# A change to a kernel

A Trainium2 kernel in raw Bass. Each change is traced through the code before it is run; then its result is given, and at the end why.

## The inputs

From the reference program:

~~~python
D_MODEL = 1024
BATCH = 1
SEQ = 256
DEPTH = 1
DEC_BATCH = 8
DEC_SEQ = 1
PAST_LEN = 1024
PAGE_SIZE = 128
GDN_HEADS = 8
GDN_DK = 64
GDN_DV = 64
GDN_CONV = 4
GDN_CHUNK = 64
GDN_QKV = 2 * GDN_HEADS * GDN_DK + GDN_HEADS * GDN_DV
DSA_HEADS = 8
DSA_KV_HEADS = 4
DSA_DH = 64
IDX_HEADS = 4
IDX_DIM = 64
TOPK_MAX = 256
Q_BLOCK = 128
MEM_LEN = 256
MEM_HEADS = 4
MEM_DH = 128
N_BRANCH = 3
BRANCH_W = 512
N_EXPERTS = 32
TOP_K = 4
D_FF = 1024
SWIGLU_LIMIT = 7.0
SWIGLU_ALPHA = 1.702
MOE_BLOCK = 128
EPS = 1e-6
SPLITS = (GDN_QKV, GDN_HEADS * GDN_DV, GDN_HEADS, GDN_HEADS,
          DSA_HEADS * DSA_DH, DSA_KV_HEADS * DSA_DH, DSA_KV_HEADS * DSA_DH,
          IDX_HEADS * IDX_DIM, IDX_DIM, IDX_HEADS,
          MEM_HEADS * MEM_DH, N_BRANCH * D_MODEL)
D_IN = sum(SPLITS)
kernel_name = "hybrid_gdn_dsa_mem_moe_step"
F32 = jnp.float32
gather_rows = jax.vmap(_rows)
~~~

The reference program's inputs, by name, type and shape:

~~~text
x_prompt: float32 [1, 256, 1024]
x_sample: float32 [8, 1, 1024]
cache_k: float32 [1, 80, 128, 4, 64]
cache_v: float32 [1, 80, 128, 4, 64]
cache_k_idx: float32 [1, 80, 128, 64]
cache_mem_k: float32 [1, 8, 256, 4, 128]
cache_mem_v: float32 [1, 8, 256, 4, 128]
state_gdn: float32 [1, 8, 8, 64, 64]
state_conv: float32 [1, 8, 3, 1536]
page_table: int32 [8, 8]
mem_prompt: float32 [1, 256, 1024]
norm_attn: float32 [1, 1024]
w_in: float32 [1, 1024, 6996]
conv_w: float32 [1, 4, 1536]
gdn_a_log: float32 [1, 8]
gdn_dt_bias: float32 [1, 8]
gdn_norm: float32 [1, 64]
norm_mem: float32 [1, 1024]
w_mem_kv: float32 [1, 1024, 1024]
w_branch: float32 [1, 3, 512, 1024]
w_out: float32 [1, 1024, 1024]
norm_ffn: float32 [1, 1024]
w_router: float32 [1, 1024, 32]
b_router: float32 [1, 32]
w_gate_up: float32 [1, 32, 1024, 2048]
b_gate_up: float32 [1, 32, 2048]
w_down: float32 [1, 32, 1024, 1024]
b_down: float32 [1, 32, 1024]
norm_final: float32 [1024]
~~~

## The kernel

This version passes the check below. Parts that the changes do not touch are left out, as marked.

~~~python
from contextlib import ExitStack
import concourse.bass as bass
from concourse import mybir
F32 = mybir.dt.float32
I32 = mybir.dt.int32
ALU = mybir.AluOpType
ACT = mybir.ActivationFunctionType
AX = mybir.AxisListType.X
P = 128
D = 1024
KD = D // P
NP, NS = 256, 8
NT = NP + NS
TOK = [(0, P), (P, P), (NP, NS)]
PAST, PAGE, NPAGES, NPOOL = 1024, 128, 8, 80
L = PAST + 1
NEG = -1e30
TAKEN = -3e38
# ... lines 19 to 26 stand in the diff
C_QKV, C_Z, C_B, C_A, C_DQ, C_DK, C_IQ, C_IK, C_IW, C_MQ, C_G = (
    0, 1536, 2048, 2056, 2064, 2576, 3088, 3344, 3408, 3412, 3924)
# ... lines 29 to 34 left out
RING_END = CHUNKS * 2048
PT0 = RING_END
HT0 = PT0 + NTILES * NT
# ... lines 38 to 43 stand in the diff
        ("sv_ps", 1), ("xT_ps", 8), ("memT_ps", 8), ("sidx_scores", 1), ("iw_ps", 1), ("sc8_ps", 1),
        ("iscore_ps", 2), ("mkT_ps", 4), ("tok_ps", 3), ("PTm_ps", 1), ("smv_step", 8),
        ("s64_ps", 1), ("PT64_ps", 1), ("sv_step", 8), ("cstate_ps", 1), ("crow_ps", 1),
# ... lines 47 to 53 stand in the diff
        ("smk_ready", 16), ("sm_exp", 1), ("sk_ready", 32), ("sa_exp", 1), ("csig_ready", 12),
        ("softplus_ready", 1), ("qksq_ready", 8), ("qkroot_ready", 8), ("eG_ready", 1),
        ("EG_ready", 4), ("gam_ready", 2), ("osq_ready", 4), ("oroot_ready", 4), ("root2_ready", 3),
        ("h2T_ready", 8), ("pexp_ready", 3), ("root3_ready", 3),
# ... lines 58 to 77 left out
def program(nc, x_prompt, x_sample, cache_k, cache_v, cache_k_idx, cache_mem_k, cache_mem_v,
# ... lines 79 to 84 left out
    with ctx:
        A = ctx.enter_context(nc.sbuf_tensor("arena", [P, ARENA], F32))
        def sb(name, cols, dt=F32):
            return ctx.enter_context(nc.sbuf_tensor(name, [P, cols], dt))
        sems = {}
        def S(name):
            if name in SHARED:
                name = SHARED[name][0]
            if name not in sems:
                sems[name] = ctx.enter_context(nc.semaphore(name))
            return sems[name]
        def after(name, count):
            return S(name), SHARED[name][1] + count
        def area(at, *shape):
            n = 1
            for s in shape:
                n *= s
            v = A[:, at:at + n]
            if len(shape) == 2:
                v = v.rearrange("p (a b) -> p a b", a=shape[0])
            if len(shape) == 3:
                v = v.rearrange("p (a b c) -> p a b c", a=shape[0], b=shape[1])
            return v
        bank = [ctx.enter_context(nc.psum_tensor(f"bank{i}", [P, 512], F32)) for i in range(8)]
        ident = sb("ident", P)
        blockones = sb("blockones", P)
        ones = sb("ones", P)
        before = sb("before", P)
# ... lines 113 to 115 left out
        strict = sb("strict", 64)
        level = sb("level", 6 * 64)
        headsel = sb("headsel", 512)
        seq64 = sb("seq64", 64)
# ... lines 120 to 126 stand in the diff
        svec = area(KT0, P)
        svT = sb("svT", 64)
        gnorm = sb("gnorm", 1)
        alog = sb("alog", 2)
# ... lines 131 to 185 left out
        X = area(Z0 + 7168, 2, 512)
# ... lines 187 to 206 left out
        acc = area(Z0 + 2112, 3, 1024)
        sgate = area(Z0 + 5184, 2, NT)
        gmul = area(Z0 + 5712, 2, NT)
# ... lines 210 to 237 stand in the diff
        npass = sb("npass", 4, I32)
        cntf = sb("cntf", 8)
        ring = area(0, CHUNKS, 2048)
        block = ctx.enter_context(nc.Block())
        def w_cols(w, c0, n):
            return w.rearrange("(k p) n -> p k n", p=P)[:, :, c0:c0 + n]
        pieces = [("idx", w_cols(w_in[0], C_IQ, 324), 324), ("dkv", w_cols(w_in[0], C_DK, 512), 512),
                  ("dq", w_cols(w_in[0], C_DQ, 512), 512), ("mq", w_cols(w_in[0], C_MQ, 512), 512),
                  ("mkw", w_cols(w_mem_kv[0], 0, 512), 512), ("mvw", w_cols(w_mem_kv[0], 512, 512), 512),
# ... lines 247 to 254 stand in the diff
            i = index[name]
            w = pieces[i][2]
# ... lines 257 to 259 left out
        def wait_piece(eng, name):
            i = index[name]
            eng.wait_ge(S(f"slot{i % RING_SLOTS}_loaded"), 16 * (i // RING_SLOTS + 1))
# ... lines 263 to 274 left out
        def wait_unit(eng, n):
            per = 16 * NPAGES
            got = sum(32 if units[m][0][0] == "m" else per for m in range(n % 3, n + 1, 3))
            eng.wait_ge(S(f"kv{n % 3}_loaded"), got)
# ... lines 279 to 298 left out
        def _(sp):
            sp.dma_start(xraw[:, 0:2, :], x_prompt[0].rearrange("(a p) d -> p a d", p=P)).then_inc(S("x_loaded"), 16)
            sp.dma_start(xraw[0:NS, 2, :], x_sample.rearrange("b o d -> (b o) d")).then_inc(S("x_loaded"), 16)
            sp.dma_start(memraw, mem_prompt[0].rearrange("(a p) d -> p a d", p=P)).then_inc(S("x_loaded"), 16)
            for i, (name, src, w) in enumerate(pieces):
                if i >= RING_SLOTS:
                    old = pieces[i - RING_SLOTS][0]
                    if old in n_proj:
                        sp.wait_ge(S("proj_done"), n_proj[old])
                    else:
                        sp.wait_ge(S("br_ps"), 8 * int(old[-2 if old[0] == "g" else -1]) + (4 if old[0] == "g" and old[-1] == "0" else 8))
                done = S(f"slot{i % RING_SLOTS}_loaded")
                if name[0:2] == "br":
                    src = w_branch[0, int(name[2])]
                    if name != "br1":
                        sp.dma_start(piece_view(name), src.rearrange("(c p) n -> p c n", p=P)).then_inc(done, 16)
                    else:
                        rows = src.rearrange("(t u j d) n -> u d t j n", t=2, u=2, j=2)
                        for u in range(2):
                            for t in range(2):
                                ins = sp.dma_start(piece_view(name)[u * 64:u * 64 + 64, 2 * t:2 * t + 2, :], rows[u][:, t])
# ... lines 320 to 343 stand in the diff
            sp.wait_ge(S("out_written"), 32)
        @block.gpsimd
        def _(pool):
            n = [0]
            def link(ins):
                n[0] += 1
                ins.then_inc(S("pool_done"), 1)
                pool.wait_ge(S("pool_done"), n[0])
# ... lines 352 to 367 left out
            pool.sem_inc(S("ident_ready"), 1)
# ... lines 369 to 405 left out
            pool.sem_inc(S("consts_ready"), 1)
# ... lines 407 to 434 left out
            pool.wait_ge(*after("sv_step", NS))
# ... lines 436 to 453 left out
            pool.dma_start(acc[:, 0:2, :], x_prompt[0].rearrange("(a p) d -> p a d", p=P)).then_inc(S("xagain_loaded"), 16)
            pool.dma_start(acc[0:NS, 2, :], x_sample.rearrange("b o d -> (b o) d")).then_inc(S("xagain_loaded"), 16)
            pool.dma_start(gffn, norm_ffn[0].partition_broadcast(P)).then_inc(S("moe_small"), 16)
# ... lines 457 to 464 stand in the diff
        def _(act):
            n = [0]
            def link(ins):
                n[0] += 1
                ins.then_inc(S("act_done"), 1)
                act.wait_ge(S("act_done"), n[0])
            def signal(ins, name):
                ins.then_inc(S(name), 1)
# ... lines 473 to 479 left out
            act.sem_inc(S("root_ready"), 1)
# ... lines 481 to 516 left out
            for dst_p, dst_s, t in ((k_prompt, k_sample, ktok), (v_prompt, v_sample, vtok)):
                act.dma_start(dst_p[0, 0].rearrange("(a p) h d -> p a (h d)", p=P), t[:, 0:2, :]).then_inc(S("act_stored"), 16)
                act.dma_start(dst_s[0].rearrange("b o h d -> (b o) (h d)"), t[0:NS, 2, :]).then_inc(S("act_stored"), 16)
            act.dma_start(kidx_prompt[0, 0].rearrange("(a p) d -> p a d", p=P), iktok[:, 0:2, :]).then_inc(S("act_stored"), 16)
            act.dma_start(kidx_sample[0].rearrange("b o d -> (b o) d"), iktok[0:NS, 2, :]).then_inc(S("act_stored"), 16)
# ... lines 522 to 590 left out
            for j, (c0, w) in enumerate(TOK):
                act.wait_ge(*after("x1_ready", 2 * (j + 1)))
                link(act.activation(sqs2[0:w, :], acc[0:w, j, :], ACT.Square, accum_out=ssq[0:w, j:j + 1]))
                signal(act.activation(rinv[0:w, j:j + 1], ssq[0:w, j:j + 1], ACT.Sqrt, bias=eps[0:w, :], scale=1.0 / D), "root2_ready")
            for k in range(KD):
                act.wait_ge(*after("h2T_ps", k + 1))
# ... lines 597 to 621 stand in the diff
                signal(act.activation(rinv[0:w, j:j + 1], ssq[0:w, j:j + 1], ACT.Sqrt, bias=eps[0:w, :], scale=1.0 / D), "root3_ready")
            act.wait_ge(S("act_stored"), 16 * 8)
        @block.tensor
        def _(pe):
            def mm(out, lhsT, rhs, start=True, stop=True, **kw):
                return pe.matmul(out, lhsT, rhs, start=start, stop=stop, **kw)
            def tr(out, in_, m):
                return pe.transpose(out, in_, ident[0:m, 0:m])
            pe.wait_ge(S("ident_ready"), 1)
            pe.wait_ge(S("small_loaded"), 112)
            tr(bank[7][:, 0:64], svec[0:64, :], 64).then_inc(S("sv_ps"), 1)
# ... lines 633 to 709 left out
            for a, (c0, w) in enumerate(TOK):
# ... lines 711 to 715 left out
                tr(bank[7][0:w, 0:64], proj[0:64, IK, c0:c0 + w], 64).then_inc(S("tok_ps"), 1)
# ... lines 717 to 781 left out
            def key_scores(m):
                b, t, hf = m // 4, (m // 2) % 2, m % 2
# ... lines 784 to 786 left out
                mm(bank[6 + hf][0:64, :], QdT[:, b * 2 + t, :], ktbuf[(16 + m) % 3], m < 2, False).then_inc(S("sk_used"), 1)
            for m in range(32):
                b, t, hf = m // 4, (m // 2) % 2, m % 2
# ... lines 790 to 823 left out
            tr(bank[1][0:8, 0:64], pnew[0:64, :], 64).then_inc(S("PT64_ps"), 1)
# ... lines 825 to 877 left out
            for a in range(2):
                for h in range(8):
                    r = slice((h % 2) * 64, (h % 2) * 64 + 64)
                    for nn in range(2):
                        cs = slice(a * P + nn * 64, a * P + nn * 64 + 64)
                        o = slice(nn * 64, nn * 64 + 64)
                        half = slice((h // 2) * 64, (h // 2) * 64 + 64)
# ... lines 885 to 986 left out
            for nb in range(3):
                wait_piece(pe, f"br{nb}")
                wb = piece_view(f"br{nb}")
                for d in range(KD):
                    hf = d // 4
                    if d % 4 == 0:
                        wait_piece(pe, f"g{nb}{hf}")
# ... lines 994 to 1006 left out
            for hf in range(2):
                wait_piece(pe, f"wo{hf}")
# ... lines 1009 to 1015 left out
            for k in range(KD):
                if k >= 4:
                    pe.wait_ge(*after("h2T_ready", k - 3))
                for j, (c0, w) in enumerate(TOK):
# ... lines 1020 to 1033 stand in the diff
            mm(bank[6][:, NE:2 * NE], ones[:, :], sel[:, 0, :], False, True)
            mm(bank[6][0:NS, 2 * NE:3 * NE], before[0:NS, 0:NS], sel[0:NS, 2, :], True, False)
            mm(bank[6][0:NS, 2 * NE:3 * NE], ones[:, 0:NS], sel[:, 0, :], False, False)
            mm(bank[6][0:NS, 2 * NE:3 * NE], ones[:, 0:NS], sel[:, 1, :], False, True)
            mm(bank[6][0:1, 3 * NE:4 * NE], ones[:, 0:1], sel[:, 0, :], True, False)
            mm(bank[6][0:1, 3 * NE:4 * NE], ones[:, 0:1], sel[:, 1, :], False, False)
# ... lines 1040 to 1046 stand in the diff
            for j, (c0, w) in enumerate(TOK):
                for hf in range(2):
                    if i >= 2:
                        pe.wait_ge(*after("bd_added", i - 1))
                    mm(bank[i % 2][0:w, :], probT[0:NE, c0:c0 + w], bdn[0:NE, hf * 512:(hf + 1) * 512]).then_inc(S("bd_ps"), 1)
                    i += 1
# ... lines 1053 to 1106 stand in the diff
            def link(ins):
                n[0] += 1
                ins.then_inc(S("ve_done"), 1)
                ve.wait_ge(S("ve_done"), n[0])
            def signal(ins, name):
                ins.then_inc(S(name), 1)
            def bc(ap, *shape):
                return ap.to_broadcast(list(shape))
# ... lines 1115 to 1125 left out
                signal(ve.tensor_scalar(hT[:, k, :], bank[k][:, 0:NT], svT[:, k:k + 1], None, ALU.mult), "hT_ready")
            for k in range(KD):
# ... lines 1128 to 1134 stand in the diff
            for l in range(6):
                link(ve.tensor_scalar(lv_i[:, :], xc_i[:, :], l, None, ALU.logical_shift_right))
                link(ve.tensor_scalar(level[:, l * 64:(l + 1) * 64], lv_i[:, :], 1, None, ALU.is_equal))
# ... lines 1138 to 1140 left out
            for i in range(4):
                s0 = (i % 2) * 64
                for h in range(2):
                    at = Z0 + 9216 + i
# ... lines 1145 to 1159 left out
            for a in range(2):
                ve.wait_ge(*after("iscore_ps", a + 1))
                for i in range(4):
# ... lines 1163 to 1167 left out
                    if i == 3:
                        ve.sem_inc(S("iscore_read"), 1)
# ... lines 1170 to 1183 left out
            def scale(i):
# ... lines 1185 to 1216 left out
            for h in range(4):
                at = Z0 + 4096 + h * 33
# ... lines 1219 to 1224 left out
            for t in range(2):
                for u in range(2):
                    for j in range(2):
                        at = Z0 + 3072 + t * 64 + 4 * t + 2 * u + j
# ... lines 1229 to 1268 left out
            ve.sem_inc(S("so_read"), 3)
# ... lines 1270 to 1277 left out
            ve.sem_inc(S("crow_ready"), 1)
# ... lines 1279 to 1329 left out
            for a in range(2):
                for w, cols in ((0, Gcols), (1, becols)):
# ... lines 1332 to 1335 left out
                    if w == 0:
# ... lines 1337 to 1339 left out
                        ve.sem_inc(S("row_read"), 1)
                        signal(ve.tensor_tensor(g3, g3, incl[:, :].unsqueeze(1).to_broadcast([P, 8, 64]), ALU.add), "gdiff_ready")
                    else:
# ... lines 1343 to 1345 left out
                        ve.sem_inc(S("row_read"), 1)
# ... lines 1347 to 1460 left out
            for hf in range(2):
                for j, (c0, w) in enumerate(TOK):
                    ve.wait_ge(S("x1_ps"), hf * 3 + j + 1)
                    link(ve.tensor_tensor(acc[0:w, j, hf * 512:(hf + 1) * 512], acc[0:w, j, hf * 512:(hf + 1) * 512],
                                          bank[hf * 3 + j][0:w, :], ALU.add))
            ve.sem_inc(S("x1_ready"), 6)
# ... lines 1467 to 1473 stand in the diff
                ve.wait_ge(*after("logit_ps", 3))
                lg = logit[0:w, j, :]
                link(ve.tensor_tensor(lg, bank[4][0:w, j * NE:(j + 1) * NE], brt[0:w, :], ALU.add))
# ... lines 1477 to 1482 left out
                link(ve.tensor_scalar(cntf[0:w, 5:6], cntf[0:w, 4:5], -1.0, float(TOPK), ALU.mult, ALU.add))
                link(ve.tensor_tensor_scan(cum, ones[0:w, 0:NE], eq, 0.0, ALU.mult, ALU.add))
                link(ve.tensor_scalar(cum, cum, cntf[0:w, 5:6], None, ALU.is_le))
                link(ve.tensor_tensor(eq, eq, cum, ALU.mult))
# ... lines 1487 to 1503 stand in the diff
            link(ve.reduce_sum(cntf[0:1, 6:7], cntf[0:1, 1:MAX_PASSES], AX))
            signal(ve.tensor_scalar(npass[0:1, 0:1], cntf[0:1, 6:7], 1.0, None, ALU.add), "passes_known")
            ve.wait_ge(*after("probT_ps", 1))
            signal(ve.tensor_copy(probT[0:NE, :], bank[7][0:NE, 0:NT]), "probT_ready")
            i = 0
            for j, (c0, w) in enumerate(TOK):
                for hf in range(2):
                    ve.wait_ge(*after("bd_ps", i + 1))
                    signal(ve.tensor_tensor(acc[0:w, j, hf * 512:(hf + 1) * 512], acc[0:w, j, hf * 512:(hf + 1) * 512],
                                            bank[i % 2][0:w, :], ALU.add), "bd_added")
                    i += 1
# ... lines 1515 to 1575 stand in the diff
                ve.wait_ge(*after("root3_ready", j + 1))
                link(ve.reciprocal(rinv[0:w, j:j + 1], rinv[0:w, j:j + 1]))
                signal(ve.scalar_tensor_tensor(out=acc[0:w, j, :], in0=acc[0:w, j, :], scalar=rinv[0:w, j:j + 1], in1=gfin[0:w, :],
# ... lines 1579 to 1602 left out
~~~

## The check

Each version is built for the chip and then run in the instruction-level simulator with its race detector on. The run must end, and the outputs must be finite and agree with the reference within bounds. A version can fail by a data race, a semaphore race, a deadlock, NaN or inf, wrong values, a read of memory that it has not written, or a refusal by the build. The simulator fills memory that was never written with NaN and refuses most reads of bytes that still belong to an earlier tile. The race detector takes semaphore waits and drains, with what follows from them, as order. Queue order serves between TensorE's matmuls and transposes, except in the row-tile case below; on another engine it does not order a compute instruction's write after an earlier compute instruction's read, whatever the distance. It also counts as data races, when nothing orders them, two engines on one PSUM bank and 32-partition quadrant, reads included; two matmuls from different row tiles of one tiling mode into one bank and quadrant; and two Pool instructions in which different Q7 cores both read or both write the same 16 partitions, the cores being counted from each operand's start partition. A wait on an engine's compute instruction covers its earlier compute instructions. Most reads of SBUF or PSUM bytes last written under another tensor's name are refused, padding included.

## Change 1, to the kernel above

~~~diff
--- before.py
+++ after.py
@@ -19,8 +19,9 @@
 EPS = 1e-6
 NE, TOPK, FF = 32, 4, 1024
 SLOTS = 64
-PAIRS = NE // 2
+HALF = FF // 2
 CHUNKS = 12
+DN = CHUNKS - KD
 LIMIT, ALPHA = 7.0, 1.702
 TOP_PROMPT, TOP_SAMPLE = 64, 256
 MAX_PASSES = -(-NT // SLOTS)
@@ -38,6 +39,8 @@
 OT0 = HT0 + KD * NT
 Z0 = OT0 + 12 * NT
 ARENA = Z0 + 12064
+PROB0 = Z0 + 7424
+SCOL0 = PROB0 + 3 * (NE + 1)
 assert KT0 + 1536 <= RING_END
 ORDERS = {
     "te_steps": [
@@ -47,7 +50,7 @@
         ("qksum_ps", 8), ("bg_ps", 1), ("G_ps", 1), ("GT_ps", 1), ("EG_ps", 4), ("BEs_ps", 1),
         ("row_ps", 4), ("kk_ps", 2), ("kvtok_ps", 2), ("ksr_ps", 1), ("uw_ps", 2), ("kS_ps", 1),
         ("vnr_ps", 1), ("outer_ps", 4), ("so_ps", 1), ("osum_ps", 4), ("h2T_ps", 8),
-        ("logit_ps", 3), ("bgu_ps", 1), ("rank_ps", 1), ("probT_ps", 1), ("bd_ps", 6),
+        ("logit_ps", 3), ("rank_ps", 1), ("probT_ps", 1), ("bd_ps", 6),
     ],
     "act_steps": [
         ("root_ready", 1), ("relu32_ready", 3), ("mkT_ready", 4), ("tok_ready", 3),
@@ -120,7 +123,7 @@
         seq64t = sb("seq64t", 8)
         head32 = sb("head32", 32)
         seq32t = sb("seq32t", 8)
-        iota_slot = sb("iota_slot", SLOTS)
+        iota_slot = sb("iota_slot", P)
         eps = sb("eps", 1)
         xc_i, ec_i, lv_i, slot_i = (area(KT0 + 128 + 64 * i, 64).bitcast(I32) for i in range(4))
         ptab = sb("ptab", 64, I32)
@@ -210,28 +213,27 @@
         M0 = PT0
         h2 = area(M0, 3, 1024)
         h2T = area(M0 + 3072, KD, NT)
-        xg = area(M0 + 5184, KD, 128)
-        actT = area(M0 + 6208, 8, 64)
-        gb = area(M0 + 6720, 8, 64)
-        sg = area(M0 + 7232, 8, 64)
-        ub = area(M0 + 7744, 8, 64)
-        yT = area(M0 + 8256, KD, 128)
-        yr = area(M0 + 9280, 1024)
-        Sg = area(M0 + 10304, 3, 2, 64)
-        Sw = area(M0 + 10688, 3, 2, 64)
-        SwT = area(M0 + 11072, NT)
+        xgT = area(M0 + 5184, 4, P)
+        xgs = area(M0 + 5696, HALF)
+        gate = area(M0 + 6208, HALF)
+        up = area(M0 + 6720, HALF)
+        sig = area(M0 + 7232, HALF)
+        actT = area(M0 + 7744, 4, P)
+        yx = area(M0 + 8256, HALF)
+        Sg = area(M0 + 8768, 3, SLOTS)
+        Sw = area(M0 + 8960, 3, P)
+        SwT = area(M0 + 9344, 3 * P)
+        brow = area(M0 + 9728, 2 * FF)
         gffn = area(Z0 + 10540, 1024)
         gfin = area(M0 + 12368, 1024)
         assert M0 + 13392 <= Z0, (M0 + 13392, Z0)
         bdn = area(Z0 + 6400, 1024)
-        bgr = area(Z0 + 7424, 4, 128)
-        bguT = area(Z0 + 7936, 512)
         wr = area(Z0 + 8448, KD, NE)
         brt = area(Z0 + 8704, NE)
         logit = area(Z0 + 8736, 3, NE)
-        prob = area(Z0 + 8832, 3, NE)
+        prob = area(PROB0, 3, NE + 1)
         sel = area(Z0 + 8928, 3, NE)
-        slotcol = area(Z0 + 9024, 3, NE)
+        slotcol = area(SCOL0, 3, NE + 1)
         probT = area(Z0 + 9120, NT)
         rt = area(Z0 + 9384, 4, NE)
         sqs2 = area(Z0 + 9512, 1024)
@@ -247,8 +249,8 @@
                   ("q", w_cols(w_in[0], 0, 512), 512), ("k", w_cols(w_in[0], 512, 512), 512),
                   ("v", w_cols(w_in[0], 1024, 512), 512), ("z", w_cols(w_in[0], C_Z, 528), 528)]
         for n in range(3):
-            gate = [(f"g{n}{hf}", w_cols(w_in[0], C_G + n * D + hf * 512, 512), 512) for hf in range(2)]
-            pieces += [gate[0], (f"br{n}", None, None), gate[1]]
+            gates = [(f"g{n}{hf}", w_cols(w_in[0], C_G + n * D + hf * 512, 512), 512) for hf in range(2)]
+            pieces += [gates[0], (f"br{n}", None, None), gates[1]]
         pieces += [("wo0", w_cols(w_out[0], 0, 512), 512), ("wo1", w_cols(w_out[0], 512, 512), 512)]
         index = {name: i for i, (name, _, _) in enumerate(pieces)}
         def piece_view(name):
@@ -320,24 +322,35 @@
                                 ins.then_inc(S("br1_part") if (u, t) != (1, 1) else done, 16)
                 else:
                     sp.dma_start(piece_view(name), src).then_inc(done, 16)
+            def load_gate_up(v, e):
+                for j in range(KD):
+                    sp.wait_ge(S("gu_free"), v * KD + (j + 1))
+                    sp.dma_start(ring[:, j, :], w_gate_up[0, bass.DynSlice(e, 1), j * P:(j + 1) * P, :]
+                                 .rearrange("o p n -> (o p) n")).then_inc(S(f"chunk{j}_loaded"), 16)
+                sp.wait_ge(S("bias_ps"), v + 1)
+                sp.dma_start(brow[0:1, :], b_gate_up[0, bass.DynSlice(e, 1)]).then_inc(S("brow_loaded"), 16)
+            def load_down(v, e):
+                for j in range(DN):
+                    sp.wait_ge(S("dn_free"), v * DN + (j + 1))
+                    r0 = j * 2 * P
+                    sp.dma_start(ring[:, KD + j, :].rearrange("p (c n) -> p c n", c=2),
+                                 w_down[0, bass.DynSlice(e, 1), r0:r0 + 2 * P, :]
+                                 .rearrange("o (c p) n -> p (o c) n", p=P)).then_inc(S(f"chunk{KD + j}_loaded"), 16)
             sp.wait_ge(S("x1_ps"), 6)
-            sp.sem_inc(S("ring_free"), CHUNKS)
+            sp.sem_inc(S("gu_free"), KD)
+            sp.sem_inc(S("dn_free"), DN)
+            sp.sem_inc(S("bias_ps"), 1)
             sp.wait_ge(*after("passes_known", 1))
             passes = sp.value_load(npass[0:1, 0:1], min_val=1, max_val=MAX_PASSES)
             with sp.Fori(0, passes) as q:
-                with sp.Fori(0, PAIRS) as p:
-                    for half in range(2):
-                        e = sp.snap(p * 2 + half)
-                        for j in range(CHUNKS):
-                            sp.wait_ge(S("ring_free"), (q * NE + p * 2 + half) * CHUNKS + j + 1)
-                            if j < KD:
-                                sp.dma_start(ring[:, j, :], w_gate_up[0, bass.DynSlice(e, 1), j * P:(j + 1) * P, :]
-                                             .rearrange("o p n -> (o p) n")).then_inc(S(f"chunk{j}_loaded"), 16)
-                            else:
-                                r0 = (j - KD) * 2 * P
-                                sp.dma_start(ring[:, j, :].rearrange("p (c n) -> p c n", c=2),
-                                             w_down[0, bass.DynSlice(e, 1), r0:r0 + 2 * P, :]
-                                             .rearrange("o (c p) n -> p (o c) n", p=P)).then_inc(S(f"chunk{j}_loaded"), 16)
+                v0 = sp.snap(q * NE)
+                load_gate_up(v0, 0)
+                with sp.Fori(0, NE - 1) as e:
+                    v = sp.snap(q * NE + e)
+                    e1 = sp.snap(e + 1)
+                    load_gate_up(v + 1, e1)
+                    load_down(v, e)
+                load_down(v0 + (NE - 1), NE - 1)
             sp.wait_ge(*after("y_ready", 3))
             sp.dma_start(y_prompt[0].rearrange("(a p) d -> p a d", p=P), acc[:, 0:2, :]).then_inc(S("out_written"), 16)
             sp.dma_start(y_sample.rearrange("b o d -> (b o) d"), acc[0:NS, 2, :]).then_inc(S("out_written"), 16)
@@ -457,8 +470,6 @@
             pool.dma_start(brt, b_router[0].partition_broadcast(P)).then_inc(S("moe_small"), 16)
             pool.dma_start(wr, w_router[0].rearrange("(k p) n -> p k n", p=P)).then_inc(S("moe_small"), 16)
             pool.dma_start(bdn[0:NE, :], b_down[0]).then_inc(S("moe_small"), 16)
-            pool.dma_start(bgr, b_gate_up[0].rearrange("e (m c) -> (e m) c", c=P).rearrange("(g r) c -> r g c", r=P))\
-                .then_inc(S("moe_small"), 16)
             pool.wait_ge(S("x1_ps"), 6)
             pool.dma_start(gfin, norm_final.partition_broadcast(P)).then_inc(S("gfin_loaded"), 16)
         @block.scalar
@@ -597,25 +608,41 @@
                 signal(act.activation(h2T[:, k, :], bank[k % 4][:, 0:NT], ACT.Copy), "h2T_ready")
             for j, (c0, w) in enumerate(TOK):
                 act.wait_ge(S("lmax_ready"), j + 1)
-                signal(act.activation(prob[0:w, j, :], logit[0:w, j, :], ACT.Exp, bias=cntf[0:w, j:j + 1]), "pexp_ready")
+                signal(act.activation(prob[0:w, j, 0:NE], logit[0:w, j, :], ACT.Exp, bias=cntf[0:w, j:j + 1]), "pexp_ready")
             act.wait_ge(*after("passes_known", 1))
             passes = act.value_load(npass[0:1, 0:1], min_val=1, max_val=MAX_PASSES)
+            act.sem_inc(S("xgT_ready"), 1)
+            def rows_out(g):
+                act.wait_ge(S("xg_ps"), g + 1)
+                act.activation(xgs, bank[0][:, :], ACT.Copy).then_inc(S("xgs_ready"), 1)
+            def columns_out(g):
+                act.wait_ge(S("xgT_ps"), g + 1)
+                act.activation(xgT, bank[1][:, :].rearrange("p (a b) -> p a b", a=4), ACT.Copy).then_inc(S("xgT_ready"), 1)
+            def sigmoid(v):
+                act.wait_ge(S("gate_clipped"), v + 1)
+                act.activation(sig, gate, ACT.Sigmoid, scale=ALPHA).then_inc(S("moe_sig"), 1)
+            def act_out(v):
+                act.wait_ge(S("actT_ps"), v + 1)
+                act.activation(actT, bank[5][:, :].rearrange("p (a b) -> p a b", a=4), ACT.Copy).then_inc(S("actT_ready"), 1)
+            def y_out(v):
+                act.wait_ge(S("dn_free"), v * DN + 2 * DN)
+                act.activation(yx, bank[4][:, :], ACT.Copy).then_inc(S("yx_ready"), 1)
             with act.Fori(0, passes) as q:
-                with act.Fori(0, PAIRS) as p:
-                    it = q * PAIRS + p
-                    act.wait_ge(S("xg_ps"), it + 1)
-                    for j in range(2):
-                        act.activation(xg[:, 4 * j:4 * j + 4, :], bank[j][:, :].rearrange("p (a b) -> p a b", a=4), ACT.Copy)\
-                            .then_inc(S("xg_ready"), 1)
-                    for half in range(2):
-                        act.wait_ge(S("gate_clipped"), it * 2 + half + 1)
-                        act.activation(sg, gb, ACT.Sigmoid, scale=ALPHA).then_inc(S("moe_sig"), 1)
-                        act.wait_ge(S("ring_free"), (it * 2 + half + 2) * CHUNKS)
-                        act.activation(yT[:, :, half * 64:half * 64 + 64],
-                                       bank[4][:, :].rearrange("p (a b) -> p a b", a=8), ACT.Copy).then_inc(S("yT_ready"), 1)
-                    act.wait_ge(S("y_ps"), it + 1)
-                    for j in range(2):
-                        act.activation(yr[:, j * 512:(j + 1) * 512], bank[j][:, :], ACT.Copy).then_inc(S("yr_ready"), 1)
+                v0, g0 = act.snap(q * NE), act.snap(q * (NE + 1))
+                rows_out(g0)
+                columns_out(g0)
+                rows_out(g0 + 1)
+                sigmoid(v0)
+                columns_out(g0 + 1)
+                with act.Fori(0, NE - 1) as e:
+                    v, g = act.snap(q * NE + e), act.snap(q * (NE + 1) + e)
+                    act_out(v)
+                    rows_out(g + 2)
+                    sigmoid(v + 1)
+                    columns_out(g + 2)
+                    y_out(v)
+                act_out(v0 + (NE - 1))
+                y_out(v0 + (NE - 1))
             for j, (c0, w) in enumerate(TOK):
                 act.wait_ge(*after("acc_final", 1))
                 link(act.activation(sqs2[0:w, :], acc[0:w, j, :], ACT.Square, accum_out=ssq[0:w, j:j + 1]))
@@ -1020,14 +1047,11 @@
                     last = tr(bank[k % 4][:, c0:c0 + w], h2[0:w, j, k * P:(k + 1) * P], w)
                 last.then_inc(S("h2T_ps"), 1)
             pe.wait_ge(*after("h2T_ready", KD))
-            pe.wait_ge(S("moe_small"), 16 * 5)
+            pe.wait_ge(S("moe_small"), 16 * 4)
             for j, (c0, w) in enumerate(TOK):
                 for k in range(KD):
                     last = mm(bank[4][0:w, j * NE:(j + 1) * NE], h2T[:, k, c0:c0 + w], wr[:, k, :], k == 0, k == KD - 1)
                 last.then_inc(S("logit_ps"), 1)
-            for g in range(4):
-                last = tr(bank[5][:, g * P:(g + 1) * P], bgr[:, g, :], P)
-            last.then_inc(S("bgu_ps"), 1)
             pe.wait_ge(S("sel_ready"), 3)
             mm(bank[6][:, 0:NE], before[:, :], sel[:, 0, :])
             mm(bank[6][:, NE:2 * NE], before[:, :], sel[:, 1, :], True, False)
@@ -1040,7 +1064,7 @@
             mm(bank[6][0:1, 3 * NE:4 * NE], ones[0:NS, 0:1], sel[0:NS, 2, :], False, True).then_inc(S("rank_ps"), 1)
             pe.wait_ge(S("prob_ready"), 3)
             for j, (c0, w) in enumerate(TOK):
-                last = tr(bank[7][0:NE, c0:c0 + w], prob[0:w, j, :], w)
+                last = tr(bank[7][0:NE, c0:c0 + w], prob[0:w, j, 0:NE], w)
             last.then_inc(S("probT_ps"), 1)
             pe.wait_ge(*after("probT_ready", 1))
             i = 0
@@ -1053,54 +1077,89 @@
             pe.wait_ge(*after("bd_added", 6))
             pe.wait_ge(*after("passes_known", 1))
             passes = pe.value_load(npass[0:1, 0:1], min_val=1, max_val=MAX_PASSES)
+            pe.sem_inc(S("SwT_ps"), 1)
+            half_rows = (slice(0, SLOTS), slice(SLOTS, P))
+            def gather(g):
+                pe.wait_ge(S("Sg_ready"), g + 1)
+                for j, (c0, w) in enumerate(TOK):
+                    for hf in range(2):
+                        last = mm(bank[0][half_rows[hf], :], Sg[0:w, j, :], h2[0:w, j, hf * HALF:(hf + 1) * HALF], j == 0, j == 2)
+                last.then_inc(S("xg_ps"), 1)
+            def transpose_tokens(g):
+                pe.wait_ge(S("xgs_ready"), g + 1)
+                pe.wait_ge(S("xgT_ready"), g + 1)
+                for j in range(4):
+                    last = tr(bank[1][:, j * P:(j + 1) * P], xgs[:, j * P:(j + 1) * P], P)
+                last.then_inc(S("xgT_ps"), 1)
+            def gate_up(v, g, between):
+                pe.wait_ge(S("xgT_ready"), g + 2)
+                pe.wait_ge(S("brow_loaded"), (v + 1) * 16)
+                quarters = [(m // 2, m % 2, m * HALF) for m in range(4)]
+                for gu, hf, c0 in quarters:
+                    last = mm(bank[2 + gu][half_rows[hf], :], ones[0:1, 0:SLOTS], brow[0:1, c0:c0 + HALF], True, False)
+                last.then_inc(S("bias_ps"), 1)
+                for k in range(KD):
+                    pe.wait_ge(S(f"chunk{k}_loaded"), (v + 1) * 16)
+                    for gu, hf, c0 in quarters:
+                        last = mm(bank[2 + gu][half_rows[hf], :], xgT[:, k % 4, (k // 4) * SLOTS:(k // 4 + 1) * SLOTS],
+                                  ring[:, k, c0:c0 + HALF], False, k == KD - 1)
+                    last.then_inc(S("gu_free"), 1)
+                    if k in between:
+                        between[k]()
+            def transpose_act(v):
+                pe.wait_ge(S("act_ready"), v + 1)
+                pe.wait_ge(S("SwT_ready"), v + 1)
+                for j in range(4):
+                    last = tr(bank[5][:, j * P:(j + 1) * P], gate[:, j * P:(j + 1) * P], P)
+                last.then_inc(S("actT_ps"), 1)
+            def transpose_choice(v):
+                pe.wait_ge(S("Sw_ready"), v + 1)
+                pe.wait_ge(S("actT_ready"), v + 1)
+                for j, (c0, w) in enumerate(TOK):
+                    last = tr(bank[5][:, c0:c0 + w], Sw[0:w, j, :], w)
+                last.then_inc(S("SwT_ps"), 1)
+            def down(v):
+                pe.wait_ge(S("actT_ready"), v + 1)
+                pe.wait_ge(S("yx_ready"), v + 1)
+                for k in range(KD):
+                    if k % 2 == 0:
+                        pe.wait_ge(S(f"chunk{KD + k // 2}_loaded"), (v + 1) * 16)
+                    for hf in range(2):
+                        c0 = (k % 2) * D + hf * HALF
+                        last = mm(bank[4][half_rows[hf], :], actT[:, k % 4, (k // 4) * SLOTS:(k // 4 + 1) * SLOTS],
+                                  ring[:, KD + k // 2, c0:c0 + HALF], k == 0, k == KD - 1)
+                    if k % 2 == 1:
+                        last.then_inc(S("dn_free"), 1)
+            def spread(v, j):
+                c0 = TOK[j][0]
+                if j == 0:
+                    pe.wait_ge(S("yx_ready"), v + 1)
+                    pe.wait_ge(S("SwT_ready"), v + 1)
+                pe.wait_ge(S("y_added"), v * 6 + (2 * j + 1))
+                for hf in range(2):
+                    mm(bank[6 + hf][:, :], SwT[half_rows[hf], c0:c0 + P], yx[half_rows[hf], :]).then_inc(S("add_ps"), 1)
             with pe.Fori(0, passes) as q:
-                with pe.Fori(0, PAIRS) as p:
-                    it = pe.snap(q * PAIRS + p)
-                    pe.wait_ge(S("slots_built"), it + 1)
-                    pe.wait_ge(S("yr_ready"), it * 2)
-                    for d in range(KD):
-                        for j, (c0, w) in enumerate(TOK):
-                            last = mm(bank[d // 4][:, (d % 4) * P:(d % 4 + 1) * P], h2[0:w, j, d * P:(d + 1) * P],
-                                      Sg[0:w, j, :, :].rearrange("p a b -> p (a b)"), j == 0, j == 2)
-                    last.then_inc(S("xg_ps"), 1)
-                    pe.wait_ge(S("SwT_ready"), it)
-                    for j, (c0, w) in enumerate(TOK):
-                        last = tr(bank[5][:, c0:c0 + w], Sw[0:w, j, :, :].rearrange("p a b -> p (a b)"), w)
-                    last.then_inc(S("SwT_ps"), 1)
-                    pe.wait_ge(S("xg_ready"), it * 2 + 2)
-                    for half in range(2):
-                        loaded = pe.snap((it * 2 + half + 1) * 16)
-                        pe.wait_ge(S("act_ready"), it * 2 + half)
-                        for k in range(KD):
-                            pe.wait_ge(S(f"chunk{k}_loaded"), loaded)
-                            for m in range(16):
-                                last = mm(bank[2 + m // 8][:, (m % 8) * 64:(m % 8) * 64 + 64],
-                                          ring[:, k, m * P:(m + 1) * P], xg[:, k, half * 64:half * 64 + 64],
-                                          k == 0 and m % 8 == 0, k == KD - 1, skip_group_check=True)
-                            last.then_inc(S("ring_free"), 1)
-                        pe.wait_ge(S("act_ready"), it * 2 + half + 1)
-                        pe.wait_ge(S("yT_ready"), it * 2 + half)
-                        for m in range(8):
-                            if m % 2 == 0:
-                                pe.wait_ge(S(f"chunk{KD + m // 2}_loaded"), loaded)
-                            for d in range(KD):
-                                last = mm(bank[4][:, d * 64:(d + 1) * 64],
-                                          ring[:, KD + m // 2, (m % 2) * D + d * P:(m % 2) * D + (d + 1) * P],
-                                          actT[:, m, :], m == 0 and d == 0, m == 7, skip_group_check=True)
-                            if m % 2 == 1:
-                                last.then_inc(S("ring_free"), 1)
-                    pe.wait_ge(S("yT_ready"), it * 2 + 2)
-                    for d in range(KD):
-                        last = tr(bank[d // 4][:, (d % 4) * P:(d % 4 + 1) * P], yT[:, d, :], P)
-                    last.then_inc(S("y_ps"), 1)
-                    pe.wait_ge(S("yr_ready"), it * 2 + 2)
-                    pe.wait_ge(S("SwT_ready"), it + 1)
-                    i = 0
-                    for j, (c0, w) in enumerate(TOK):
-                        for hf in range(2):
-                            pe.wait_ge(S("y_added"), it * 6 + max(i - 1, 0))
-                            mm(bank[6 + i % 2][0:w, :], SwT[:, c0:c0 + w], yr[:, hf * 512:(hf + 1) * 512]).then_inc(S("add_ps"), 1)
-                            i += 1
+                v0, g0 = pe.snap(q * NE), pe.snap(q * (NE + 1))
+                gather(g0)
+                transpose_tokens(g0)
+                gate_up(v0, g0, {6: lambda: gather(g0 + 1)})
+                transpose_tokens(g0 + 1)
+                with pe.Fori(0, NE - 1) as e:
+                    v, g = pe.snap(q * NE + e), pe.snap(q * (NE + 1) + e)
+                    transpose_act(v)
+                    gate_up(v + 1, g + 1, {0: lambda: spread(v, 0), 1: lambda: spread(v, 1), 2: lambda: spread(v, 2),
+                                           4: lambda: transpose_choice(v), 6: lambda: gather(g + 2)})
+                    transpose_tokens(g + 2)
+                    down(v)
+                last_v = v0 + (NE - 1)
+                transpose_act(last_v)
+                for j in range(3):
+                    spread(last_v, j)
+                transpose_choice(last_v)
+                down(last_v)
+            last_v = pe.snap(passes * NE)
+            for j in range(3):
+                spread(last_v, j)
         @block.vector
         def _(ve):
             n = [0]
@@ -1128,7 +1187,8 @@
                 ve.wait_ge(*after("memT_ps", k + 1))
                 signal(ve.tensor_scalar(memT[:, k, :], bank[k][:, 0:NP], svT[:, 8 + k:9 + k], None, ALU.mult), "memT_ready")
             ve.wait_ge(S("consts_ready"), 1)
-            link(ve.tensor_copy(iota_slot[:, :], slot_i[:, :]))
+            link(ve.tensor_copy(iota_slot[:, 0:SLOTS], slot_i[:, :]))
+            link(ve.tensor_copy(iota_slot[:, SLOTS:P], slot_i[:, :]))
             ve.wait_ge(S("consts_ready"), 1)
             link(ve.tensor_scalar(ec_i[:, :], ec_i[:, :], 63, None, ALU.bitwise_and))
             link(ve.tensor_tensor(xc_i[:, :], xc_i[:, :], ec_i[:, :], ALU.bitwise_xor))
@@ -1467,7 +1527,7 @@
             for j, (c0, w) in enumerate(TOK):
                 ve.wait_ge(*after("root2_ready", j + 1))
                 link(ve.reciprocal(rinv[0:w, j:j + 1], rinv[0:w, j:j + 1]))
-                ve.wait_ge(S("moe_small"), 16 * 5)
+                ve.wait_ge(S("moe_small"), 16 * 4)
                 signal(ve.scalar_tensor_tensor(out=h2[0:w, j, :], in0=acc[0:w, j, :], scalar=rinv[0:w, j:j + 1], in1=gffn[0:w, :],
                                                op0=ALU.mult, op1=ALU.mult), "h2_ready")
             for j, (c0, w) in enumerate(TOK):
@@ -1487,17 +1547,15 @@
                 signal(ve.tensor_tensor(sel[0:w, j, :], gt, eq, ALU.add), "sel_ready")
                 ve.wait_ge(S("sel_ready"), j + 1)
                 ve.wait_ge(*after("pexp_ready", j + 1))
-                link(ve.tensor_tensor(prob[0:w, j, :], prob[0:w, j, :], sel[0:w, j, :], ALU.mult))
-                link(ve.reduce_sum(cntf[0:w, 6:7], prob[0:w, j, :], AX))
+                link(ve.tensor_tensor(prob[0:w, j, 0:NE], prob[0:w, j, 0:NE], sel[0:w, j, :], ALU.mult))
+                link(ve.reduce_sum(cntf[0:w, 6:7], prob[0:w, j, 0:NE], AX))
                 link(ve.reciprocal(cntf[0:w, 7:8], cntf[0:w, 6:7]))
-                signal(ve.tensor_scalar(prob[0:w, j, :], prob[0:w, j, :], cntf[0:w, 7:8], None, ALU.mult), "prob_ready")
-            ve.wait_ge(*after("bgu_ps", 1))
-            link(ve.tensor_copy(bguT, bank[5][:, :]))
+                signal(ve.tensor_scalar(prob[0:w, j, 0:NE], prob[0:w, j, 0:NE], cntf[0:w, 7:8], None, ALU.mult), "prob_ready")
             ve.wait_ge(*after("rank_ps", 1))
             for j, (c0, w) in enumerate(TOK):
-                link(ve.tensor_scalar(slotcol[0:w, j, :], bank[6][0:w, j * NE:(j + 1) * NE], 1.0, None, ALU.add))
-                link(ve.tensor_tensor(slotcol[0:w, j, :], slotcol[0:w, j, :], sel[0:w, j, :], ALU.mult))
-                link(ve.tensor_scalar(slotcol[0:w, j, :], slotcol[0:w, j, :], -1.0, None, ALU.add))
+                link(ve.tensor_scalar(slotcol[0:w, j, 0:NE], bank[6][0:w, j * NE:(j + 1) * NE], 1.0, None, ALU.add))
+                link(ve.tensor_tensor(slotcol[0:w, j, 0:NE], slotcol[0:w, j, 0:NE], sel[0:w, j, :], ALU.mult))
+                link(ve.tensor_scalar(slotcol[0:w, j, 0:NE], slotcol[0:w, j, 0:NE], -1.0, None, ALU.add))
             link(ve.reduce_max(cntf[0:1, 0:1], bank[6][0:1, 3 * NE:4 * NE], AX))
             for m in range(1, MAX_PASSES):
                 link(ve.tensor_scalar(cntf[0:1, m:m + 1], cntf[0:1, 0:1], float(m * SLOTS), None, ALU.is_gt))
@@ -1515,61 +1573,84 @@
             ve.wait_ge(*after("bd_added", 6))
             ve.wait_ge(*after("passes_known", 1))
             passes = ve.value_load(npass[0:1, 0:1], min_val=1, max_val=MAX_PASSES)
+            link(ve.memset(prob[:, :, NE:NE + 1], 0.0))
+            link(ve.memset(slotcol[:, :, NE:NE + 1], -1.0))
+            link(ve.memset(yx, 0.0))
+            ve.memset(SwT, 0.0).then_inc(S("SwT_ready"), 1)
+            ve.sem_inc(S("yx_ready"), 1)
+            ve.sem_inc(S("y_added"), 1)
+            tiles_of = ((slice(0, 2), P), (slice(2, 3), NS))
+            def column(at, j, w, e):
+                nj = j.stop - j.start
+                return A[0:w, bass.DynSlice(e + (at + j.start * (NE + 1)), nj, NE + 1 if nj > 1 else 1)]
+            def choice(e):
+                for j, w in tiles_of:
+                    nj = j.stop - j.start
+                    ve.tensor_tensor(Sg[0:w, j, :], iota_slot[0:w, 0:SLOTS].unsqueeze(1).to_broadcast([w, nj, SLOTS]),
+                                     bc(column(SCOL0, j, w, e).unsqueeze(2), w, nj, SLOTS), ALU.is_equal).then_inc(S("Sg_step"), 1)
+            def choice_ready(g):
+                ve.wait_ge(S("Sg_step"), g * 2 + 2)
+                ve.sem_inc(S("Sg_ready"), 1)
+            def weighted_choice(v, e):
+                ve.wait_ge(S("SwT_ps"), v + 1)
+                for j, w in tiles_of:
+                    nj = j.stop - j.start
+                    ve.tensor_tensor(Sw[0:w, j, :], iota_slot[0:w, :].unsqueeze(1).to_broadcast([w, nj, P]),
+                                     bc(column(SCOL0, j, w, e).unsqueeze(2), w, nj, P), ALU.is_equal).then_inc(S("Sw_step"), 1)
+                ve.wait_ge(S("Sw_step"), v * 4 + 2)
+                for j, w in tiles_of:
+                    nj = j.stop - j.start
+                    ve.tensor_tensor(Sw[0:w, j, :], Sw[0:w, j, :], bc(column(PROB0, j, w, e).unsqueeze(2), w, nj, P), ALU.mult)\
+                        .then_inc(S("Sw_step"), 1)
+                ve.wait_ge(S("Sw_step"), v * 4 + 4)
+                ve.sem_inc(S("Sw_ready"), 1)
+            def SwT_out(v):
+                ve.wait_ge(S("SwT_ps"), v + 2)
+                ve.tensor_copy(SwT[:, 0:NT], bank[5][:, 0:NT]).then_inc(S("SwT_ready"), 1)
+            def activation(v):
+                ve.wait_ge(S("gu_free"), v * KD + 2 * KD)
+                ve.tensor_scalar(gate, bank[2][:, :], LIMIT, None, ALU.min).then_inc(S("gate_clipped"), 1)
+                ve.tensor_scalar(up, bank[3][:, :], LIMIT, -LIMIT, ALU.min, ALU.max).then_inc(S("up_clipped"), 1)
+                ve.wait_ge(S("up_clipped"), v + 1)
+                ve.wait_ge(S("moe_sig"), v + 1)
+                ve.scalar_tensor_tensor(out=gate, in0=up, scalar=1.0, in1=gate, op0=ALU.add, op1=ALU.mult)\
+                    .then_inc(S("gated"), 1)
+                ve.wait_ge(S("gated"), v + 1)
+                ve.tensor_tensor(gate, gate, sig, ALU.mult).then_inc(S("act_ready"), 1)
+            def add_outputs(v):
+                for j, (c0, w) in enumerate(TOK):
+                    for hf in range(2):
+                        at = acc[0:w, j, hf * HALF:(hf + 1) * HALF]
+                        ve.wait_ge(S("add_ps"), v * 6 + (2 * j + hf + 1))
+                        ve.tensor_tensor(at, at, bank[6 + hf][0:w, :], ALU.add).then_inc(S("y_added"), 1)
             with ve.Fori(0, passes) as q:
-                with ve.Fori(0, PAIRS) as p:
-                    it = ve.snap(q * PAIRS + p)
-                    ve.wait_ge(S("SwT_ps"), it)
-                    for j, w in ((slice(0, 2), P), (slice(2, 3), NS)):
-                        nj = j.stop - j.start
-                        for ee in range(2):
-                            at = Z0 + 9024 + j.start * NE
-                            sc = A[0:w, bass.DynSlice(p * 2 + (at + ee), 1 if nj == 1 else nj, 1 if nj == 1 else NE)]
-                            ve.tensor_tensor(Sg[0:w, j, ee, :], iota_slot[0:w, :].unsqueeze(1).to_broadcast([w, nj, 64]),
-                                             bc(sc.unsqueeze(2), w, nj, 64), ALU.is_equal).then_inc(S("Sg_step"), 1)
-                    ve.wait_ge(S("Sg_step"), it * 4 + 4)
-                    for j, w in ((slice(0, 2), P), (slice(2, 3), NS)):
-                        nj = j.stop - j.start
-                        for ee in range(2):
-                            at = Z0 + 8832 + j.start * NE
-                            pr = A[0:w, bass.DynSlice(p * 2 + (at + ee), 1 if nj == 1 else nj, 1 if nj == 1 else NE)]
-                            ve.tensor_tensor(Sw[0:w, j, ee, :], Sg[0:w, j, ee, :], bc(pr.unsqueeze(2), w, nj, 64), ALU.mult)\
-                                .then_inc(S("Sw_step"), 1)
-                    ve.wait_ge(S("Sw_step"), it * 4 + 4)
-                    ve.sem_inc(S("slots_built"), 1)
-                    ve.wait_ge(S("SwT_ps"), it + 1)
-                    ve.wait_ge(S("add_ps"), it * 6)
-                    ve.tensor_copy(SwT, bank[5][:, 0:NT]).then_inc(S("SwT_ready"), 1)
-                    for half in range(2):
-                        eb = p * 32 + (Z0 + 7936 + 16 * half)
-                        g_b = A[:, bass.DynSlice(eb, 8)]
-                        u_b = A[:, bass.DynSlice(eb + 8, 8)]
-                        ve.wait_ge(S("ring_free"), (it * 2 + half + 1) * CHUNKS + KD)
-                        ve.tensor_tensor(gb, bank[2][:, :].rearrange("p (a b) -> p a b", a=8), bc(g_b.unsqueeze(2), P, 8, 64),
-                                         ALU.add).then_inc(S("gb_step"), 1)
-                        ve.wait_ge(S("gb_step"), (it * 2 + half) * 2 + 1)
-                        ve.tensor_scalar(gb, gb, LIMIT, None, ALU.min).then_inc(S("gate_clipped"), 1)
-                        ve.tensor_tensor(ub, bank[3][:, :].rearrange("p (a b) -> p a b", a=8), bc(u_b.unsqueeze(2), P, 8, 64),
-                                         ALU.add).then_inc(S("ub_step"), 1)
-                        ve.wait_ge(S("ub_step"), (it * 2 + half) * 2 + 1)
-                        ve.tensor_scalar(ub, ub, LIMIT, -LIMIT, ALU.min, ALU.max).then_inc(S("ub_step"), 1)
-                        ve.wait_ge(S("ub_step"), (it * 2 + half) * 2 + 2)
-                        ve.wait_ge(S("moe_sig"), it * 2 + half + 1)
-                        ve.scalar_tensor_tensor(out=gb, in0=ub, scalar=1.0, in1=gb, op0=ALU.add, op1=ALU.mult)\
-                            .then_inc(S("gb_step"), 1)
-                        ve.wait_ge(S("gb_step"), (it * 2 + half) * 2 + 2)
-                        ve.tensor_tensor(actT, gb, sg, ALU.mult).then_inc(S("act_ready"), 1)
-                        ve.wait_ge(S("act_ready"), it * 2 + half + 1)
-                    i = 0
-                    for j, (c0, w) in enumerate(TOK):
-                        for hf in range(2):
-                            ve.wait_ge(S("add_ps"), it * 6 + i + 1)
-                            ve.tensor_tensor(acc[0:w, j, hf * 512:(hf + 1) * 512], acc[0:w, j, hf * 512:(hf + 1) * 512],
-                                             bank[6 + i % 2][0:w, :], ALU.add).then_inc(S("y_added"), 1)
-                            i += 1
-                    ve.wait_ge(S("y_added"), it * 6 + 6)
+                v0, g0 = ve.snap(q * NE), ve.snap(q * (NE + 1))
+                choice(0)
+                choice_ready(g0)
+                ve.wait_ge(S("xg_ps"), g0 + 1)
+                choice(1)
+                choice_ready(g0 + 1)
+                activation(v0)
+                with ve.Fori(0, NE - 1) as e:
+                    v, g = ve.snap(q * NE + e), ve.snap(q * (NE + 1) + e)
+                    add_outputs(v)
+                    weighted_choice(v, e)
+                    ve.wait_ge(S("xg_ps"), g + 2)
+                    choice(e + 2)
+                    choice_ready(g + 2)
+                    SwT_out(v)
+                    activation(v + 1)
+                last_v = v0 + (NE - 1)
+                add_outputs(last_v)
+                weighted_choice(last_v, NE - 1)
+                SwT_out(last_v)
+                ve.wait_ge(S("SwT_ready"), last_v + 2)
                 ve.tensor_scalar(slotcol[:, 0:2, :], slotcol[:, 0:2, :], -float(SLOTS), None, ALU.add).then_inc(S("next_pass"), 1)
                 ve.tensor_scalar(slotcol[0:NS, 2, :], slotcol[0:NS, 2, :], -float(SLOTS), None, ALU.add).then_inc(S("next_pass"), 1)
                 ve.wait_ge(S("next_pass"), q * 2 + 2)
+            last_v = ve.snap(passes * NE)
+            add_outputs(last_v)
+            ve.wait_ge(S("y_added"), last_v * 6 + 7)
             ve.sem_inc(S("acc_final"), 1)
             ve.wait_ge(S("gfin_loaded"), 16)
             for j, (c0, w) in enumerate(TOK):
~~~

### Trace

1. Hunks, in order.
- Constants: `PAIRS` goes; `HALF`=512 and `DN`=4 come; `PROB0`, `SCOL0` are defined.
- `bgu_ps` leaves `te_steps`; `iota_slot` widens to 128.
- Areas from M0 are relaid; `bgr`, `bguT` go; `prob` and `slotcol` get 33 columns.
- The piece list's `gate` becomes `gates`.
- SP: loads split into `load_gate_up`/`load_down`, with `gu_free`, `dn_free`, `bias_ps`, `brow`.
- Pool: the `bgr` load goes; waits on `moe_small` drop to 64.
- ACT, PE, VE: one expert per trip, software-pipelined, over banks 0 to 7.

2. Space. From M0: `h2T` ends at 5184, `xgT` 5696, `xgs` 6208, `gate` 6720, `up` 7232, `sig` 7744, `actT` 8256, `yx` 8768, `Sg` 8960, `Sw` 9344, `SwT` 9728, `brow` 11776; `gfin` starts at 12368. `prob` covers Z0+7424..7523 and `slotcol` ..7622, clear of `bdn` (ends 7424) and `wr` (8448). All are in `arena`, so no tensor-name change arises. `brow` waits for `x1_ps` 6 and `passes_known`, so the branch operands beneath it are finished.

3. Removed waits. `bgu_ps` leaves order list, producer and consumer together, so `after("rank_ps", 1)` stays consistent. `moe_small` now gets gffn, brt, wr, bdn: 4×16=64, matching `16 * 4`. Without the rename, the piece loop would have rebound the area `gate`; `gates` avoids that.

4. Layout. `gather` puts slots 0..63 with d 0..511 in rows 0..63 of bank 0 and d 512..1023 in rows 64..127. Block j transposed gives columns 0..63 for d block j and 64..127 for block j+4. `xgT[:, k % 4, (k // 4) * SLOTS:...]` is therefore d block k. Quarter m takes w columns m*512: m 0,1 are gate (bank 2), 2,3 up (bank 3), as the old m//8 split did. `actT` follows the same rule, and `ring[:, KD + k // 2, (k % 2) * D ...]` holds ff rows k*128. `Sw` repeats the slots through the doubled iota, so SwT rows 64..127 pair with `yx` rows 64..127. Values agree.

5. PSUM flags. Do two groups in bank 0, 2, 3 or 4 clear one another? Each starts on rows 0..63 or 64..127, and `first_mm` clears only the quadrants written, per the Trainium skill's PSUM page. The bias matmul covers all 512 columns with start True and the weights add with False. `spread` has row tiles 0 and 64, but `bank[6 + hf]` separates them; the K=1 and K=8 matmuls all start at row 0.

6. Uninitialised bytes. `spread` j=2 reads SwT columns 256..383; 264..383 come from `ve.memset(SwT, 0.0)`. `yx` is zeroed for v=0. Column 32 of `slotcol` is set to -1 on all partitions, and `choice(e + 2)` at e=30 reads it; after subtraction it is -65 and still matches no slot. `choice(0)` reads columns written under link.

7. SP counts. `gu_free` starts at 8; v=0 needs 1..8. v=1, j=0 needs 9, the first release of gate_up(0). `dn_free` starts at 4; v=1 needs 5. `bias_ps` starts at 1; v=1 needs 2, given after brow was read. Each chunk semaphore has one DMA in flight, since PE waits for the load before releasing. SP issues load 1 before down 0; PE runs gate_up(1) before down(0), so no cycle there. At pass 2, v=32 needs 257 = 8+248+1, reached by gate_up(31) in trip e=30.

8. Tokens. xgT_ready starts at 1; `transpose_tokens(g)` needs g+1 (columns g-1 out of bank 1), `gate_up(v, g)` needs g+2 (columns g out). Can ACT overwrite `xgT` while gate_up(v) reads it? `columns_out(g+1)` waits for xgT_ps, whose transpose follows gate_up on PE; matmuls complete in order. Bank 0 for gather(g+1) was read by rows_out(g), which transpose_tokens(g) awaited. Per pass 33 gathers, transposes and outputs run: 2+31, matching `q * (NE + 1)`.

9. `Sg` at a pass start: `choice(0)` carries no xg_ps wait. Could gather g0+32 still be reading? VE had finished `add_outputs(last_v)`, whose add_ps comes from matmuls after that gather on PE. Ordered.

10. Banks 2, 3 and `gate`. `activation(v)` waits v*8+16 = 8 initial + 8(v+1), so all of gate_up(v) is done. gate_up(v+1) follows `transpose_act(v)`, which waits `act_ready`, after both clips. In-place use of `gate`: sigmoid reads after gate_clipped, the product waits for moe_sig and up_clipped, the last product waits for `gated`. Rewriting `gate`, `up` or `sig` for v+1 follows gu_free of v+1, behind that PE wait.

11. Bank 5 is shared. `transpose_act(v)` waits SwT_ready v+1: SwT_out(v-1) has read it. `transpose_choice(v)` waits actT_ready v+1: act_out(v) has read it. `SwT_out(v)` waits SwT_ps v+2 = initial 1 plus v+1. It overwrites SwT only after spread(v), which PE issues earlier at k=0..2. `Sw` is rewritten only after SwT_ps v+1.

12. Bank 4 and `yx`. down(v) waits yx_ready v+1, y_out(v-1) done. `y_out(v)` waits 4v+8, after down(v) and therefore after spread(v) read yx. spread(v) distributes expert v-1: at v=32 it pairs y 31 with choice 31 across the pass boundary. `actT` is rewritten after transpose_act(v+1), later on PE than down(v).

13. Banks 6, 7. y_added starts at 1; spread(v,1) needs 6v+3, both adds of tile 0. VE reads one bank only after its own matmul's add_ps. The final wait `last_v * 6 + 7` is 1+6(last_v+1). Rank and probT reads precede VE's initial y_added.

14. Deadlock, trip e: VE add_outputs(v) uses spread at k=0..2; weighted_choice then feeds transpose_choice at k=4, with act_out(v) already possible; choice(e+2) feeds gather at k=6. ACT's rows_out comes next, then VE activation(v+1) with sigmoid, then columns_out, then down and y_out. Last trip: adds, choice, down, y_out; the order matches. No cycle appears in the first or second pass either.

15. Pass step. `slotcol` is lowered after SwT_ready last_v+2, a completion following every reader of it; next_pass 2q+2 covers the next reads. Initial increments mixing two engines (gu_free, dn_free, bias_ps, yx_ready) are all consumed before the other engine can add.

16. New operands: `column` steps 33 over two tiles with start e+at+j.start*33, matching the width. Constant-start `DynSlice` appears for experts 0, 1 and NE-1; whether the builder objects is not shown, a small residual risk, as are name clashes in omitted lines.

17. Weighing: no fault followed to a failure. The riskiest access is bank 5's alternation with in-place `SwT`, closed by `pe.wait_ge(S("SwT_ready"), v + 1)` and `pe.wait_ge(S("actT_ready"), v + 1)`. The forecast is a pass.

Verdict before the run: it passes the check (chance of passing: 83 in 100).

### Result

The version passed the check.

## Why change 1 passed

A near version failed with a semaphore race:

~~~text
SemaphoreRace: PE (I-6315) increments semaphore 110:dn_free from 7 to 8 and is not ordered after SP (I-8382)'s wait for it >= 5, which can be met by PE (I-6299) (incremented it to 5) and also by this update: on hardware the wait may pass after either.
~~~

From that version to this one:

~~~diff
--- before.py
+++ after.py
@@ -626,5 +626,5 @@
                 act.activation(actT, bank[5][:, :].rearrange("p (a b) -> p a b", a=4), ACT.Copy).then_inc(S("actT_ready"), 1)
             def y_out(v):
-                act.wait_ge(S("y_ps"), v + 1)
+                act.wait_ge(S("dn_free"), v * DN + 2 * DN)
                 act.activation(yx, bank[4][:, :], ACT.Copy).then_inc(S("yx_ready"), 1)
             with act.Fori(0, passes) as q:
@@ -1129,9 +1129,6 @@
                         last = mm(bank[4][half_rows[hf], :], actT[:, k % 4, (k // 4) * SLOTS:(k // 4 + 1) * SLOTS],
                                   ring[:, KD + k // 2, c0:c0 + HALF], k == 0, k == KD - 1)
-                        if k == KD - 1 and hf == 1:
-                            last.then_inc(S("y_ps"), 1)
-                        elif k % 2 == 1 and hf == 1:
-                            last.then_inc(S("dn_free"), 1)
-                pe.sem_inc(S("dn_free"), 1)
+                    if k % 2 == 1:
+                        last.then_inc(S("dn_free"), 1)
             def spread(v, j):
                 c0 = TOK[j][0]
~~~

The easiest place to break is the release of ring chunks 8 to 11. SP reloads chunk `KD + j` after `sp.wait_ge(S("dn_free"), v * DN + (j + 1))`, so each count must mean that the matmuls reading that chunk are done. Here `if k % 2 == 1:` / `last.then_inc(S("dn_free"), 1)` puts all four increments on matmuls. The Trainium skill (PSUM page) states that matmuls complete in program order and that an update attached to an engine instruction fires on its completion. From the initial 4, `down(0)` therefore gives 5, 6, 7, 8 in chunk order.

The near version attached only three. Its last matmul raised `y_ps`, and `pe.sem_inc(S("dn_free"), 1)` supplied the fourth. The same page says a sequencer instruction waits only for earlier ones to be dispatched, so that increment may overtake the matmuls' increments. The message shows this: SP's wait for 5, meant for the first release, can also be met by the update seen as 7 to 8. Chunk 8 could then be reloaded while still being read; on a chip, not run.

With the count tied to completion, `act.wait_ge(S("dn_free"), v * DN + 2 * DN)` can replace `y_ps`: 4v+8 is the initial 4 plus 4(v+1), so bank 4 is finished.

The trace in hindsight. The forecast was right. Steps 7 and 12 decided the place that mattered: `dn_free` starts at 4, v=1 needs 5, and `y_out(v)` waits 4v+8. Neither step notes that all four increments ride on matmuls, the point on which the near version failed; step 8 states in-order completion only for `xgT`.

Step 15 is false for `dn_free`: "are all consumed before the other engine can add". After chunk 8 loads, `down(0)` may raise `dn_free` to 5 before SP's waits for 2, 3 and 4; SP's own earlier increment of 4 already meets those.

The result settles step 16's doubts: constant-start `DynSlice` builds, and no omitted name clashes. Step 16 rested there on left-out lines.

To carry over. When one semaphore's releases come from several instructions, check that every increment is attached to the engine instruction whose completion it reports or to a later compute instruction of that engine, or stands behind a wait or an explicit drain that covers that instruction. A bare `sem_inc` after matmuls can overtake their increments and meet a wait meant for an earlier one.
